# A change to a kernel

A Trainium2 kernel in raw Bass. Each change is traced through the code before it is run; then its result is given, and at the end why.

## The inputs

From the reference program:

~~~python
D_MODEL = 1024
BATCH = 1
SEQ = 512
DEPTH = 1
N_HEADS = 8
HEAD_DIM = 64
N_KV_GROUPS = 2
HEADS_PER_GROUP = N_HEADS // N_KV_GROUPS
ATTN_WIDTH = N_HEADS * HEAD_DIM
KV_WIDTH = N_KV_GROUPS * HEAD_DIM
CMP_BLOCK = 32
CMP_STRIDE = 16
CMP_HIDDEN = 128
SEL_BLOCK = 64
SEL_TOP = 16
WINDOW = 512
Q_CHUNK = 64
FORCE_BONUS = 1.0e4
NEG_INF = -1.0e30
CONV_CH = 512
CONV_WIDTH = 31
FFN_DIM = 2816
FFN_CONV_WIDTH = 3
NORM_EPS = 1e-6
IN_SIZES = (ATTN_WIDTH, KV_WIDTH, KV_WIDTH, KV_WIDTH, KV_WIDTH, KV_WIDTH, KV_WIDTH,
            3 * N_HEADS, 2 * CONV_CH, 2 * D_MODEL)
N_IN = sum(IN_SIZES)
MIX_WIDTH = D_MODEL
ATTN_HEAD_DIM = 64
ATTN_WIDTH_2 = MIX_WIDTH // 2
ATTN_HEADS = ATTN_WIDTH_2 // ATTN_HEAD_DIM
ATTN_KV_HEADS = ATTN_HEADS // 4
ATTN_KV_WIDTH = ATTN_KV_HEADS * ATTN_HEAD_DIM
WINDOW_2 = 128
ATTN_BLOCK = 128
HGRN_KEY_DIM = 128
HGRN_WIDTH = MIX_WIDTH - ATTN_WIDTH_2
HGRN_HEADS = HGRN_WIDTH // HGRN_KEY_DIM
HGRN_VAL_DIM = HGRN_WIDTH // HGRN_HEADS
N_MOD = 6
def setup_inputs(seed=0):
    out = dict(first_inputs(seed))
    for name, value in second_inputs(seed + 1).items():
        if name != "x":
            out[name + "_2"] = value
    return out
def setup_inputs(seed=0):
    import zlib
    import numpy as np
    out = dict(_drawn_inputs(seed))
    spreads = {}
    factors = {'cmp_pe_k': 8.0,
     'cmp_pe_v': 2.763,
     'conv_dw_b': 3.592,
     'conv_ln_g': 2.725,
     'conv_ln_b': 7.485,
     'ffn_dw_b': 3.975,
     'mix_norm_g_2': 4.079,
     'b_in_2': 3.925,
     'attn_sinks_2': 64.0,
     'attn_out_g_2': 23.265,
     'hgrn_lb_logits_2': 8.0,
     'hgrn_out_g_2': 7.863,
     'ffn_norm_g_2': 3.659,
     'conv_b_2': 26.377}
    for name, (base, spread) in spreads.items():
        noise = np.random.default_rng([zlib.crc32(name.encode()), seed]).standard_normal(out[name].shape)
        drawn = base * np.exp(spread * noise) if base else spread * noise
        out[name] = __import__('jax').numpy.asarray(drawn.astype(out[name].dtype))
    for name, factor in factors.items():
        out[name] = (out[name] * factor).astype(out[name].dtype)
    return out
~~~

## The kernel

This version passes the check below. Parts that the changes do not touch are left out, as marked.

~~~python
import numpy as np
import concourse.bass as bass
from concourse import mybir
from contextlib import ExitStack
F32 = mybir.dt.float32
F32R = mybir.dt.float32r
I32 = mybir.dt.int32
U8 = mybir.dt.uint8
ALU = mybir.AluOpType
ACT = mybir.ActivationFunctionType
AX = mybir.AxisListType
P = 128
D = 1024
T = 512
KD = D // P
QT = T // P
HEADS = 8
DH = 64
PAIRS = HEADS // 2
CMP_BLOCK, CMP_STRIDE = 32, 16
NCMP = (T - CMP_BLOCK) // CMP_STRIDE + 1
# ... lines 22 to 24 left out
FFN = 2816
FT = FFN // P
# ... lines 27 to 31 left out
HG = 4
NMOD = 6
LEVELS = [1, 2, 4, 8, 16, 32, 64]
S_CMP, S_Q, S_K, S_V, S_U, S_MERGE = 0, 2, 6, 8, 10, 18
# ... lines 36 to 42 stand in the diff
CHUNKS += [(b, (2 * c, 2 * c + 1), n) for n, b in enumerate(ALL[:-1]) for c in range(2)]
CHUNKS += [(256, (h,), len(ALL) - 1) for h in range(HG)]
# ... lines 45 to 50 stand in the diff
    return j + EARLY_CHUNKS if 0 <= j < len(CHUNKS) - EARLY_CHUNKS else None
def off_chunk_at(j):
# ... lines 53 to 58 left out
def small_rows():
    sizes = [("norm1_g", 8), ("norm2_g", 8), ("final_g", 8), ("mix_norm_g_2", 8), ("ffn_norm_g_2", 8),
# ... lines 61 to 67 stand in the diff
        where[name] = (at, n)
        at += n
    return where, at
def evacuations():
    bank, freed = {}, {}
    count = {"act": 0, "dve": 0}
    def out(s, who):
        count[who] += 1
        freed[s] = (who, count[who])
# ... lines 77 to 86 left out
    for s in range(S_END):
# ... lines 88 to 95 left out
        elif s < S_DOWN:
            out(s, "dve")
# ... lines 98 to 111 stand in the diff
            out(s, "dve")
        elif (s - S_DOWN2) % 6 >= 4:
            out(s, "dve")
    return bank, freed
def build(nc, a, out):
    where, n_small = small_rows()
    BANK, FREED = evacuations()
    NSM = (n_small + P - 1) // P
    ctx = ExitStack()
    with ctx:
        base = (nc.sbuf_base + 63) // 64 * 64
        end = nc.sbuf_usable_end
        offset = [base]
        def sb(name, shape, dtype=F32, at=None):
            size = int(np.prod(shape[1:])) * (1 if dtype == U8 else 4)
            if at is None:
                at = offset[0]
                offset[0] += (size + 31) // 32 * 32
            assert at + size <= end, (name, at, size, end)
            return nc.alloc_sbuf_tensor_at(name, list(shape), dtype, offset=at)
        def sem(name):
            return nc.alloc_semaphore(name)
        raw = [sb(f"raw{i}", [P, 2048]) for i in range(2)]
        w_hi = [sb(f"w_hi{i}", [P, 8, P], F32R) for i in range(4)]
        w_lo = [sb(f"w_lo{i}", [P, 8, P], F32R) for i in range(4)]
        xT = sb("xT", [P, KD, T])
        h_at = offset[0]
        h_hi = sb("h_hi", [P, KD, T], F32R)
        h_lo = sb("h_lo", [P, KD, T], F32R)
        ident = sb("ident", [P, P])
        ones = sb("ones", [P, P])
# ... lines 143 to 145 left out
        sq = sb("sq", [P, 2, T])
        hn = sb("hn", [P, 2, T])
        mod = sb("mod", [P, NMOD * KD])
        gain2 = sb("gain2", [P, 2, KD])
        cond = sb("cond", [P, KD])
# ... lines 151 to 155 left out
        gates = sb("gates", [P, QT, 24])
# ... lines 157 to 159 left out
        vN = sb("vN", [P, 2, QT, P])
        mg_at = offset[0]
        mg = sb("mg", [P, 2 * KD, T])
        w1 = [sb(f"w1_{n}", [P, CMP_BLOCK, P], at=mg_at + n * 16384) for n in range(2)]
# ... lines 164 to 168 left out
        wg_hi = sb("wg_hi", [P, KD, 24], F32R, at=acc_at + 5120)
        wg_lo = sb("wg_lo", [P, KD, 24], F32R, at=acc_at + 6144)
# ... lines 171 to 176 left out
        hc = sb("hc", [P, 3, 2, 2, 32])
# ... lines 178 to 184 left out
        blk = sb("blk", [P, 2, CMP_BLOCK, NCMP], at=sc_at + 8192)
# ... lines 186 to 194 left out
        top1 = offset[0]
        offset[0] = G0
        g_hi = sb("g_hi", [P, FT, T], F32R)
# ... lines 198 to 206 stand in the diff
        v2N = sb("v2N", [P, QT, P])
        hq = sb("hq", [P, HG, T])
# ... lines 209 to 213 left out
        iN = sb("iN", [P, QT, T])
        qd = sb("qd", [P, HG, T // 2])
        kd = sb("kd", [P, HG, T])
# ... lines 217 to 229 stand in the diff
        ps = [nc.alloc_psum_tensor(f"ps{i}", [P, 512], F32) for i in range(8)]
        raw_in = [sem(f"raw_in{i}") for i in range(2)]
# ... lines 232 to 238 stand in the diff
        squared, summed, rooted, inverted = sem("squared"), sem("summed"), sem("rooted"), sem("inverted")
        normed, n_hi, n_lo = sem("normed"), sem("n_hi"), sem("n_lo")
        blocks_ready, hid_done, hid_copied, gelu_parts, gelu_done = (
            sem("blocks_ready"), sem("hid_done"), sem("hid_copied"), sem("gelu_parts"), sem("gelu_done"))
        cmp_kv_done, cmp_kv_copied = sem("cmp_kv_done"), sem("cmp_kv_copied")
        wg_split_hi, wg_split, gate_done, gate_ready = sem("wg_split_hi"), sem("wg_split"), sem("gate_done"), sem("gate_ready")
        sig_ready, cbias_ready = sem("sig_ready"), sem("cbias_ready")
# ... lines 246 to 249 left out
        pc_copied, ps_copied, pw_copied = sem("pc_copied"), sem("ps_copied"), sem("pw_copied")
        pv_done, o_copied = sem("pv_done"), sem("o_copied")
        tap_done, ln_sum, ln_centred, ln_sq, ln_sqsum, ln_root, ln_norm, cv_ready, cv_hi_done, cv_lo_done = (
            sem("tap_done"), sem("ln_sum"), sem("ln_centred"), sem("ln_sq"), sem("ln_sqsum"), sem("ln_root"),
            sem("ln_norm"), sem("cv_ready"), sem("cv_hi_done"), sem("cv_lo_done"))
        att_hi_done, att_lo_done, gate_sig = sem("att_hi_done"), sem("att_lo_done"), sem("gate_sig")
        merged, m_hi, m_lo = sem("merged"), sem("m_hi"), sem("m_lo")
# ... lines 257 to 263 stand in the diff
            sem("f_ready"), sem("k_scaled"), sem("q_scaled"), sem("chunk_done"), sem("lvl_done"),
            sem("sel_done"), sem("off_copied"), sem("f_merged"), sem("g_merged"))
        setup2 = sem("setup2")
# ... lines 267 to 269 left out
        n2_sq, n2_sum, n2_root, n2_norm, n2_hi, n2_lo = (
            sem("n2_sq"), sem("n2_sum"), sem("n2_root"), sem("n2_norm"), sem("n2_hi"), sem("n2_lo"))
        av_done, av_copied, r_sq, r_sum, r_var, r_inv, r_root, r_norm, r_hi, r_lo, gate2_silu = (
            sem("av_done"), sem("av_copied"), sem("r_sq"), sem("r_sum"), sem("r_var"), sem("r_inv"), sem("r_root"),
# ... lines 274 to 279 stand in the diff
            return sm[:, at + i:at + i + n] if isinstance(i, int) else sm[:, bass.ds(i + at, n)]
        def k_tiles(w, rows_from, nk, c0, n=2 * P):
            return w[rows_from:rows_from + nk * P, bass.ds(c0, n)].rearrange("(k p) n -> p k n", p=P)
        def standard(w, c0, u, nk=KD, r0=0):
# ... lines 284 to 289 left out
        def paired_rows(w, c0, u, nk_dst=PAIRS, more=None):
# ... lines 291 to 351 left out
        def wait_bank(eng, s, shift=0):
            prev = max((t for t in range(s) if BANK[t] == BANK[s] and t in FREED), default=None)
            if prev is not None:
                who, n = FREED[prev]
                eng.wait_ge(freed[who], n + shift)
# ... lines 357 to 367 left out
        ITEMS = [(i, g, t) for i in range(PAIRS) for g in range(2) for t in range(QT)]
        NI = len(ITEMS)
        FIRST_KEYS = [max(0, t - 1) for t in range(QT)]
        def small_dmas(pool):
# ... lines 372 to 387 left out
                put(name, a[name].rearrange("(r c) -> r c", c=P))
# ... lines 389 to 395 stand in the diff
                put("attn_out_g_2", as_rows(a["attn_out_g_2"][:, g * 256:(g + 1) * 256], DH), g * DH, (g + 1) * DH)
                put("pe_k", a["cmp_pe_k"][0], g * DH, (g + 1) * DH)
# ... lines 398 to 400 left out
        def tables2(pool, link):
            pool.wait_ge(tile_done, S_FH)
            link(pool.memset(dist2[:, :], 0.0))
            link(pool.affine_select(out=dist2[:, :], in_=dist2[:, :], compare_op=ALU.is_ge, fill=MASKED,
                                    base=P, pattern=[[-1, 2 * P]], channel_multiplier=1))
            link(pool.affine_select(out=dist2[:, :], in_=dist2[:, :], compare_op=ALU.is_ge, fill=MASKED,
                                    base=-1, pattern=[[1, 2 * P]], channel_multiplier=-1))
# ... lines 408 to 431 stand in the diff
        def hgrn_pool(pool, lo):
            s = S_Q2
            pool.wait_ge(f_ready, 2 * HG)
# ... lines 435 to 455 left out
        def _(sp):
            for t in range(QT):
                sp.dma_start(x_in[:, t, :], a["x"][0, t * P:(t + 1) * P, :]).then_inc(x_loaded, 16)
            def unit(n):
                if n >= 2:
                    sp.wait_ge(lo_done, 2 * n - 2)
                for dst, src in LOADS[n]:
                    sp.dma_start(dst, src).then_inc(raw_in[n % 2], 16)
            unit(0)
            unit(1)
            for n, w in enumerate(("cmp_k_w1", "cmp_v_w1")):
# ... lines 467 to 504 stand in the diff
            with sp.Fori(0, FT // 2) as i:
                for half in range(2):
                    n = u0 + half
                    sp.wait_ge(lo_done, i * 4 + (2 * n - 2))
# ... lines 509 to 520 left out
            def link(ins):
                chain[0] += 1
                ins.then_inc(pool_chain, 1)
                pool.wait_ge(pool_chain, chain[0])
# ... lines 525 to 567 left out
        def _(act):
            chain = [0]
            def link(ins):
                chain[0] += 1
                ins.then_inc(act_chain, 1)
                act.wait_ge(act_chain, chain[0])
# ... lines 574 to 584 left out
            def evac(s, dst, func=ACT.Copy, src=None, **kw):
                act.wait_ge(tile_done, s + 1)
                act.activation(dst, ps[BANK[s]][:, :] if src is None else src, func, **kw).then_inc(freed["act"], 1)
# ... lines 588 to 623 left out
            for s in range(S_CMP, S_U):
# ... lines 625 to 627 left out
                if s < S_K:
                    evac(s, qT[:, s - S_Q, :], scale=-SCALE)
# ... lines 630 to 646 stand in the diff
                    act.activation(sgt[j % 2], ps[BANK[s]][:, :], ACT.Sigmoid).then_inc(freed["act"], 1)
# ... lines 648 to 754 left out
            def act_down(s0, norm):
                for n in range(25):
                    if n >= 5 and n % 6 in (5, 0):
                        square(norm, (n - 5) // 6 * 2 + (n % 6 == 0))
                    if n < 24:
# ... lines 760 to 787 stand in the diff
                    L = P if t == 0 else 2 * P
# ... lines 789 to 803 left out
                if c is not None:
# ... lines 805 to 810 left out
                    else:
                        dst, src = off[:, heads[0], 256:768], bank[:, :]
                    act.activation(dst, src, ACT.Copy).then_inc(off_copied, 1)
                hd = av_at(j - 1)
                if hd is not None:
# ... lines 816 to 821 stand in the diff
                n = gh_at(j)
                if n is not None:
# ... lines 824 to 862 left out
        def _(dve):
            chain = [0]
            def link(ins):
                chain[0] += 1
                ins.then_inc(dve_chain, 1)
                dve.wait_ge(dve_chain, chain[0])
# ... lines 869 to 915 left out
            for n in range(2):
# ... lines 917 to 919 left out
                for half in range(2):
                    b = blk[:, n, half * 16:(half + 1) * 16, :]
                    tok = src[:, half * 16:half * 16 + NCMP * CMP_STRIDE].rearrange("p (m i) -> p i m", i=CMP_STRIDE)
# ... lines 923 to 934 stand in the diff
            def glu(n):
                s = S_U + n // 2 * 4 + n % 2
                dve.wait_ge(freed["act"], FREED[s + 2][1])
# ... lines 938 to 946 left out
            for g in range(2):
# ... lines 948 to 953 left out
                link(dve.tensor_reduce(low, x, AX.X, ALU.min))
                dve.tensor_tensor(x, x, low.unsqueeze(2).to_broadcast([P, 16, NCMP]), ALU.subtract).then_inc(cx_ready, 1)
# ... lines 956 to 962 stand in the diff
                                       gc, ALU.mult))
                link(dve.tensor_tensor(x, x, r.unsqueeze(2).to_broadcast([P, 16, NCMP]), ALU.mult))
# ... lines 965 to 1046 left out
            for m in range(KD + 1):
                if m < KD:
# ... lines 1049 to 1053 left out
                    dve.wait_ge(freed["dve"], FREED[s][1])
                    dve.tensor_tensor(mg[:, m, :], mg[:, m, :], mg[:, KD + m, :], ALU.add).then_inc(merged, 1)
                if m:
# ... lines 1057 to 1066 stand in the diff
                wide = FT if second else 2 * FT
                per = 2 if second else 4
                dve.sem_inc(g_lo_done, 2)
                with dve.Fori(0, FT // 2) as i:
                    for j in range(4):
# ... lines 1072 to 1082 left out
                        dve.scalar_tensor_tensor(out=u[:, t, 1:T], in0=src[:, 0:T - 1], scalar=col(wname, m + wide),
                                                 in1=u[:, t, 1:T], op0=ALU.mult, op1=ALU.add).then_inc(tap1_done, 1)
# ... lines 1085 to 1090 stand in the diff
                            dve.sem_inc(prod_done, 1)
                        else:
# ... lines 1093 to 1095 left out
                    for t in range(2):
                        k = i * 2 + t
                        dve.wait_ge(g_hi_done, i * 2 + (second * FT + t + 1))
# ... lines 1099 to 1114 stand in the diff
                dve.wait_ge(freed["act"], FREED[S_FH + h][1])
                dve.tensor_scalar(hf[:, h, :], hf[:, h, :], lower[:, 3, h:h + 1], lower[:, 2, h:h + 1],
# ... lines 1117 to 1130 stand in the diff
                if n:
                    dve.wait_ge(lvl_done, n)
                dst = qd[:, :, :].rearrange("p h t -> p (h t)").rearrange("p (m c) -> p m c", c=b)
# ... lines 1134 to 1143 left out
            def take_scores(c):
                kind, heads, n = CHUNKS[c]
                if n is not None and kind > 64:
# ... lines 1147 to 1159 stand in the diff
                if nxt is not None and nxt != CHUNKS[c][2]:
                    if nxt:
                        merge_decays(nxt - 1)
# ... lines 1163 to 1171 stand in the diff
                    h = i + 4 * g
                    L = P if t == 0 else 2 * P
# ... lines 1174 to 1207 left out
                dve.scalar_tensor_tensor(out=q2T[:, i, :], in0=q2T[:, i, :], scalar=col("attn_out_g_2", i),
                                         in1=rstd[:, :], op0=ALU.mult, op1=ALU.mult).then_inc(n2_norm, 1)
# ... lines 1210 to 1235 left out
        def _(pe):
            def split_product(out_ap, w, wl, x, xl, first, last):
                pe.matmul(out_ap, w, x, start=first, stop=False)
                pe.matmul(out_ap, w, xl, start=False, stop=False)
                return pe.matmul(out_ap, wl, x, start=False, stop=last)
            def tile(s, x, xl, k0=0, first=True, last=True, part=(0, None), ready=None, signal=True):
                nk = DEPTH_OF[s]
                lo_k, hi_k = part[0], nk if part[1] is None else part[1]
                if lo_k == 0:
                    pe.wait_ge(lo_done, s + 1)
                    if first:
                        wait_bank(pe, s)
                for k in range(lo_k, hi_k):
                    if ready is not None:
                        pe.wait_ge(ready[0], ready[1] + k0 + k + 1)
                    ins = split_product(ps[BANK[s]][:, :], w_hi[s % 4][:, k, :], w_lo[s % 4][:, k, :],
# ... lines 1252 to 1266 stand in the diff
            def norm_sums(n):
# ... lines 1268 to 1282 left out
            pe.wait_ge(x_copied, KD)
# ... lines 1284 to 1307 stand in the diff
                    for g in range(2):
                        pe.matmul(ps[5][g * DH:(g + 1) * DH, 0:NCMP], w2[:, 0, :], hc[:, 2, 0, g, 0:NCMP],
# ... lines 1310 to 1314 left out
                if s == S_U + 3:
                    pe.wait_ge(cmp_kv_copied, 1)
                    pe.wait_ge(freed["act"], FREED[S_U - 1][1])
                    for g in range(2):
                        for t in range(QT):
                            for i in range(PAIRS):
                                n = (t * PAIRS + i) * 32
                                ins = pe.matmul(ps[4 + g][:, n:n + NCMP], qT[g * DH:(g + 1) * DH, i, t * P:(t + 1) * P],
# ... lines 1323 to 1329 stand in the diff
                    i, g, t = ITEMS[j]
# ... lines 1331 to 1373 left out
            for c in range(CC):
                pe.wait_ge(ln_sq, c + 1)
                pe.matmul(ps[5][:, :], ones[:, :], sq[:, c % 2, :], start=c == 0, stop=c == CC - 1).then_inc(ln_sqsum, 1)
            for s in range(S_ATTN + 1, S_CONV):
                tile(s, att_hi, att_lo)
# ... lines 1379 to 1398 stand in the diff
                with pe.Fori(0, FT // 2) as i:
                    for j in range(4):
                        s = s0 + j
                        pe.wait_ge(lo_done, i * 4 + (s + 1))
                        pe.wait_ge(freed["dve"], i * 4 + (FREED[s][1] - 4))
                        for k in range(KD):
# ... lines 1405 to 1412 stand in the diff
                for n in range(24):
                    k0, nk = PARTS[n // 2 % 3]
                    if n >= 6 and n % 6 in (0, 1):
                        norm_sum(norm, (n // 6 - 1) * 2 + n % 6)
# ... lines 1417 to 1430 stand in the diff
                if c >= 2:
                    if c - 2 < N_SEL:
                        pe.wait_ge(sel_done, c - 1)
# ... lines 1434 to 1458 left out
                if c + 1 == len(CHUNKS) or CHUNKS[c + 1][2] != n:
# ... lines 1460 to 1472 stand in the diff
                    L = P if t == 0 else 2 * P
# ... lines 1474 to 1566 left out
~~~

## The check

Each version is built for the chip and then run in the instruction-level simulator with its race detector on. The run must end, and the outputs must be finite and agree with the reference within bounds. A version can fail by a data race, a semaphore race, a deadlock, NaN or inf, wrong values, a read of memory that it has not written, or a refusal by the build. The simulator fills memory that was never written with NaN and refuses most reads of bytes that still belong to an earlier tile.

## Change 1, to the kernel above

~~~diff
--- before.py
+++ after.py
@@ -36,7 +36,8 @@
 S_ATTN, S_CONV, S_OUT, S_UP, S_DOWN = 34, 42, 50, 58, 102
 S_FH, S_QH, S_IH, S_Q2, S_KV2, S_GH = 126, 130, 134, 138, 142, 144
 S_OUT2, S_UP2, S_DOWN2, S_END = 148, 156, 200, 224
-ADA_EARLY = 4
+ADA_EARLY = 6
+ADA_UP = FT
 ALL = LEVELS + [128, 256]
 GELU_C = 0.7978845608028654
 CHUNKS = [(1, (h,), None) for h in range(HG)]
@@ -45,6 +46,7 @@
 N_SEL = HG + 2 * len(LEVELS)
 CHUNK_BANK = [3, 7]
 R_BANK = 1
+V_BANK = [2, 4, 2, 4, 5]
 OFF_AT = {(0, 1): 0, (2, 3): 128, (0, 2): 256, (0, 3): 384, (1, 2): 512, (1, 3): 640}
 EARLY_CHUNKS = S_GH - S_Q2
 def chunk_at(j):
@@ -61,7 +63,7 @@
              ("final_norm_g_2", 8), ("c_2", 8), ("conv_dw_b", 4), ("conv_ln_g", 4), ("conv_ln_b", 4),
              ("ada_b_2", 48), ("hgrn_out_g_2", 4), ("hgrn_lb_logits_2", 8), ("conv_dw_w", 124),
              ("ffn_dw_w", 132), ("ffn_dw_b", 44), ("conv_w_2", 66), ("conv_b_2", 22),
-             ("bq", 4), ("attn_out_g_2", 4), ("bk", 1), ("bqh", 4), ("bfh", 4), ("bgh", 4),
+             ("bq", 4), ("attn_out_g_2", 4), ("bk", 1), ("bv", 1), ("bqh", 4), ("bfh", 4), ("bih", 4), ("bgh", 4),
              ("pe_k", 32), ("pe_v", 32)]
     at, where = 0, {}
     for name, n in sizes:
@@ -98,14 +100,6 @@
         elif s < S_FH:
             if (s - S_DOWN) % 6 >= 4:
                 out(s, "dve")
-        elif s < S_IH:
-            out(s, "act")
-        elif s < S_Q2:
-            out(s, "dve")
-        elif s < S_KV2 + 1:
-            out(s, "act")
-        elif s < S_GH:
-            out(s, "dve")
         elif s < S_OUT2:
             out(s, "act")
         elif s < S_DOWN2:
@@ -198,9 +192,10 @@
         g_lo = sb("g_lo", [P, FT, T], F32R)
         ada_at = offset[0]
         ada = [sb(f"ada{n}", [P, KD, P], at=ada_at + 4096 * n) for n in range(2)]
+        ada_sum = [sb(f"ada_sum{n}", [P, P], at=ada_at + 8192 + 512 * n) for n in range(2)]
         ua = sq
         uv = hn
-        assert max(top1, ada_at + 8192) <= end
+        assert max(top1, ada_at + 9216) <= end
         offset[0] = G0
         q2T = sb("q2T", [P, PAIRS, T])
         k2T = sb("k2T", [P, T])
@@ -217,13 +212,12 @@
         hs = sb("hs", [P, HG, T])
         off_at = offset[0]
         off = sb("off", [P, HG, 768])
-        mask = sb("mask", [P, len(LEVELS), T], U8)
-        eye8 = sb("eye8", [P, T], U8)
+        mask = sb("mask", [P, len(LEVELS), DH], U8)
+        eye8 = sb("eye8", [P, P], U8)
         dist2 = sb("dist2", [P, 2 * P])
-        brow = sb("brow", [P, 640])
         sc2 = sb("sc2", [P, 2, 2 * P])
         pT2 = sb("pT2", [P, 2, 2 * P])
-        msk_f = sb("msk_f", [P, T], at=off_at)
+        msk_f = sb("msk_f", [P, P], at=off_at)
         assert offset[0] <= end, (offset[0], end)
         offset[0] = G0
         y_out = sb("y_out", [P, QT, D])
@@ -232,7 +226,7 @@
         hi_done, lo_done, tile_done = sem("hi_done"), sem("lo_done"), sem("tile_done")
         freed = {"act": sem("freed_by_act"), "dve": sem("freed_by_dve")}
         x_loaded, small_loaded, w1_loaded, wg_loaded = sem("x_loaded"), sem("small_loaded"), sem("w1_loaded"), sem("wg_loaded")
-        misc_loaded, brow_loaded = sem("misc_loaded"), sem("brow_loaded")
+        misc_loaded = sem("misc_loaded")
         consts = sem("consts")
         x_turned, x_copied = sem("x_turned"), sem("x_copied")
         small_turned, small_ready = sem("small_turned"), sem("small_ready")
@@ -257,7 +251,7 @@
         biased, tap1_done, silu_done, prod_done, g_hi_done, g_lo_done = (
             sem("biased"), sem("tap1_done"), sem("silu_done"), sem("prod_done"), sem("g_hi_done"), sem("g_lo_done"))
         ada_in = [sem(f"ada_in{i}") for i in range(2)]
-        ada_done, ada_ready, cond_ready, mod_ready = sem("ada_done"), sem("ada_ready"), sem("cond_ready"), sem("mod_ready")
+        ada_scaled, ada_summed, ada_done, cond_ready = sem("ada_scaled"), sem("ada_summed"), sem("ada_done"), sem("cond_ready")
         x2_ready = sem("x2_ready")
         lb_max, lb_exp, lb_ready = sem("lb_max"), sem("lb_exp"), sem("lb_ready")
         f_ready, k_scaled, q_scaled, chunk_done, lvl_done, sel_done, off_copied, f_merged, g_merged = (
@@ -274,6 +268,9 @@
             sem("r_norm"), sem("r_hi"), sem("r_lo"), sem("gate2_silu"))
         y_ready, y_turned, stored = sem("y_ready"), sem("y_turned"), sem("stored")
         y_copied = [sem("y_copied_act"), sem("y_copied_dve")]
+        v_turned, v_copied, hid_rows, hid_turned, sig_turned = (
+            sem("v_turned"), sem("v_copied"), sem("hid_rows"), sem("hid_turned"), sem("sig_turned"))
+        values_turned, values_copied = sem("values_turned"), sem("values_copied")
         act_chain, dve_chain, pool_chain = sem("act_chain"), sem("dve_chain"), sem("pool_chain")
         def col(name, i=0, n=1):
             at = where[name][0]
@@ -389,7 +386,8 @@
             for name in ("conv_dw_w", "ffn_dw_w", "conv_w_2"):
                 put(name, as_rows(a[name][0], P))
             b = a["b_in_2"]
-            for name, c0, c1 in (("bk", 512, 640), ("bqh", 768, 1280), ("bfh", 1280, 1792), ("bgh", 2304, 2816)):
+            for name, c0, c1 in (("bk", 512, 640), ("bv", 640, 768), ("bqh", 768, 1280), ("bfh", 1280, 1792),
+                                 ("bih", 1792, 2304), ("bgh", 2304, 2816)):
                 put(name, as_rows(b[:, c0:c1], P))
             for g in range(2):
                 put("bq", as_rows(b[:, g * 256:(g + 1) * 256], DH), g * DH, (g + 1) * DH)
@@ -408,24 +406,19 @@
             link(pool.memset(hg[:, :, :], 1.0))
             link(pool.memset(kd[:, :, :], 0.0))
             link(pool.memset(hs[:, :, :], 0.0))
-            rep = T // P
-            def as_mask(dst, n):
-                link(pool.tensor_copy(dst, msk_f[:, 0:n]))
             link(pool.memset(msk_f[:, :], 0.0))
-            link(pool.affine_select(out=msk_f[:, :].rearrange("p (r c) -> p r c", r=rep),
-                                    in_=msk_f[:, :].rearrange("p (r c) -> p r c", r=rep),
-                                    compare_op=ALU.not_equal, fill=1.0, base=0, pattern=[[0, rep], [-1, P]],
-                                    channel_multiplier=1))
-            as_mask(eye8[:, :], T)
+            link(pool.affine_select(out=msk_f[:, :], in_=msk_f[:, :], compare_op=ALU.not_equal, fill=1.0, base=0,
+                                    pattern=[[-1, P]], channel_multiplier=1))
+            link(pool.tensor_copy(eye8[:, :], msk_f[:, :]))
             for n, b in enumerate(LEVELS):
                 nb = P // (2 * b)
-                v = msk_f[:, :].rearrange("p (r m c) -> p r m c", r=8, m=nb)
-                link(pool.memset(msk_f[:, :], 1.0))
+                v = msk_f[:, 0:DH].rearrange("p (m c) -> p m c", m=nb)
+                link(pool.memset(msk_f[:, 0:DH], 1.0))
                 link(pool.affine_select(out=v, in_=v, compare_op=ALU.is_ge, fill=0.0, base=0,
-                                        pattern=[[0, 8], [-2 * b, nb], [0, b]], channel_multiplier=1))
+                                        pattern=[[-2 * b, nb], [0, b]], channel_multiplier=1))
                 link(pool.affine_select(out=v, in_=v, compare_op=ALU.is_ge, fill=0.0, base=b - 1,
-                                        pattern=[[0, 8], [2 * b, nb], [0, b]], channel_multiplier=-1))
-                as_mask(mask[:, n, :], T)
+                                        pattern=[[2 * b, nb], [0, b]], channel_multiplier=-1))
+                link(pool.tensor_copy(mask[:, n, :], msk_f[:, 0:DH]))
             pool.memset(msk_f[:, 0:1], 0.0).then_inc(setup2, 1)
         def pairs_of(x, b):
             return x[:, :, :].rearrange("p h t -> p (h t)").rearrange("p (m e c) -> p m e c", e=2, c=b)
@@ -467,38 +460,42 @@
                 for g in range(2):
                     sp.dma_start(w1[n][g * DH:(g + 1) * DH, :, :],
                                  a[w][0].rearrange("(i d) n -> d i n", d=DH)).then_inc(w1_loaded, 16)
-            last = S_OUT // 2
-            for n in range(2, last):
+            def ada_load(n, c0=None, count=None):
+                if n >= 2:
+                    sp.wait_ge(ada_summed, n - 1 if count is None else count)
+                sp.dma_start(ada[n % 2][:, :, :],
+                             k_tiles(a["ada_w_2"][0], 0, KD, n * P if c0 is None else c0, P)).then_inc(ada_in[n % 2], 16)
+            for n in range(2, S_OUT // 2 + 1):
                 unit(n)
-            def ada_load(n, count=None, c0=None):
-                if count is None:
-                    if n >= 2:
-                        sp.wait_ge(ada_done, n - 1)
-                    c0 = n * P
-                else:
-                    sp.wait_ge(ada_done, count)
-                sp.dma_start(ada[n % 2][:, :, :], k_tiles(a["ada_w_2"][0], 0, KD, c0, P)).then_inc(ada_in[n % 2], 16)
-            for n in range(S_OUT // 2, S_UP // 2):
+            sp.wait_ge(tile_done, S_CONV)
+            for n in range(2):
+                ada_load(n)
+            for n in range(S_OUT // 2 + 1, S_OUT // 2 + 4):
                 unit(n)
-            sp.wait_ge(m_lo, KD)
+            for n in range(3):
+                ada_load(2 * n + 2)
+                unit(S_UP // 2 + n)
+                ada_load(2 * n + 3)
+            unit(S_UP // 2 + 3)
             w = a["ffn_w_up"][0]
-            u0 = S_UP // 2
-            for n in range(2):
-                ada_load(2 * n)
-                ada_load(2 * n + 1)
-                unit(u0 + 2 * n)
-                unit(u0 + 2 * n + 1)
             with sp.Fori(0, FT // 2 - 2) as i:
                 for half in range(2):
-                    for n in ((0, 1, 2), (3,))[half]:
-                        ada_load(n, i * 4 + (ADA_EARLY + n - 1), i * (4 * P) + (ADA_EARLY + n) * P)
-                    n = u0 + 4 + half
+                    n = S_UP // 2 + 4 + half
                     sp.wait_ge(lo_done, i * 4 + (2 * n - 2))
                     sp.dma_start(raw[n % 2][:, :].rearrange("p (k n) -> p k n", k=KD),
                                  k_tiles(w, 0, KD, i * 256 + (512 + half * FFN))).then_inc(raw_in[n % 2], 16)
-            for n in range(NMOD * KD - 8, NMOD * KD):
-                ada_load(n)
-            for n in range(S_DOWN // 2, S_UP2 // 2):
+                    n = ADA_EARLY + 2 + half
+                    ada_load(n, i * 256 + n * P, i * 2 + (n - 1))
+            n = ADA_EARLY + ADA_UP - 2
+            for m in range(4):
+                unit(S_DOWN // 2 + m)
+                ada_load(n + m)
+            for m in range(24):
+                if m % 2:
+                    unit((S_DOWN + 7 + m) // 2)
+                if n + 4 + m < NMOD * KD:
+                    ada_load(n + 4 + m)
+            for n in range((S_FH + 8) // 2, S_UP2 // 2):
                 unit(n)
             w = a["w_up_2"][0]
             u0 = S_UP2 // 2
@@ -630,17 +627,22 @@
                 elif s < S_V:
                     evac(s, kT[:, s - S_K, :])
                 else:
-                    evac(s, vN[:, s - S_V, :, :].rearrange("p t n -> p (t n)"))
-            act.wait_ge(gelu_parts, 1)
-            act.activation(hc[:, 1, :, :, 0:NCMP], hc[:, 1, :, :, 0:NCMP], ACT.Tanh).then_inc(gelu_done, 1)
+                    evac(s, sq[:, s - S_V, :])
             act.wait_ge(gate_done, 1)
-            act.activation(gates[:, :, :].rearrange("p t n -> p (t n)"), ps[2][:, 0:QT * 24],
-                           ACT.Sigmoid).then_inc(gate_ready, 1)
+            act.activation(hn[0:24, 0, :], ps[2][0:24, :], ACT.Sigmoid).then_inc(gate_ready, 1)
+            for n in range(2):
+                act.wait_ge(v_turned, n + 1)
+                act.activation(vN[:, n, :, :].rearrange("p t n -> p (t n)"), ps[6 + n][:, :], ACT.Copy).then_inc(v_copied, 1)
             for s in range(S_U, S_MERGE):
                 hi(s + 4)
                 n = s - S_U
                 if n % 4 >= 2:
                     j = n // 4 * 2 + n % 2
+                    if j == 0:
+                        act.wait_ge(gelu_parts, 1)
+                        act.activation(hc[:, 1, :, :, 0:NCMP], hc[:, 1, :, :, 0:NCMP], ACT.Tanh).then_inc(gelu_done, 1)
+                        act.wait_ge(sig_turned, 1)
+                        act.wait_ge(hid_turned, 1)
                     if j >= 2:
                         act.wait_ge(freed["dve"], FREED[S_U + (n // 4 - 1) * 4 + n % 2][1])
                     act.wait_ge(tile_done, s + 1)
@@ -760,28 +762,29 @@
                         hi(s0 + n + 4)
             ffn_act(S_UP, 0)
             act_down(S_DOWN, 2)
-            act.wait_ge(tile_done, S_FH)
-            for c0, c1, at in ((640, 768, 0), (1792, 2304, P)):
-                act.dma_start(brow[:, at:at + c1 - c0],
-                              a["b_in_2"][:, c0:c1].to_broadcast([P, c1 - c0])).then_inc(brow_loaded, 16)
             root(2)
             for k in range(KD):
                 square(3, k)
             root(3)
             norm_hi(3)
+            def stage_values(n, s, bias, c):
+                if n >= 2:
+                    act.wait_ge(values_turned, n - 1)
+                evac(s, sq[:, n % 2, :], ACT.Identity, bias=col(bias, c))
             for s in range(S_FH, S_GH):
                 hi(s + 4)
-                bank = ps[BANK[s]][:, :]
                 if s < S_QH:
                     evac(s, hf[:, s - S_FH, :], ACT.Sigmoid, bias=col("bfh", s - S_FH))
                 elif s < S_IH:
                     evac(s, hq[:, s - S_QH, :], ACT.Silu, bias=col("bqh", s - S_QH))
                 elif s < S_Q2:
-                    pass
+                    stage_values(s - S_IH, s, "bih", s - S_IH)
                 elif s < S_KV2:
                     evac(s, q2T[:, s - S_Q2, :], ACT.Identity, scale=-SCALE, bias=nq_bias[:, s - S_Q2:s - S_Q2 + 1])
                 elif s == S_KV2:
                     evac(s, k2T[:, :], ACT.Identity, bias=col("bk"))
+                else:
+                    stage_values(HG, s, "bv", 0)
             for j in range(NI + 2):
                 if j < NI:
                     i, g, t = ITEMS[j]
@@ -816,6 +819,7 @@
                     act.wait_ge(av_done, hd + 1)
                     act.activation(hq[:, hd, :], ps[CHUNK_BANK[hd % 2]][:, :], ACT.Copy).then_inc(av_copied, 1)
                     act.wait_ge(av_copied, hd + 1)
+                    act.wait_ge(values_turned, HG + 1)
                     if hd >= 2:
                         act.wait_ge(r_sum, hd - 1)
                     act.activation(sq[:, hd % 2, :], hq[:, hd, :], ACT.Square).then_inc(r_sq, 1)
@@ -923,12 +927,14 @@
                     ins = dve.tensor_tensor(b, tok, pe_v[:, half * 16:(half + 1) * 16].unsqueeze(2)
                                             .to_broadcast([P, 16, NCMP]), ALU.add)
                 ins.then_inc(freed["dve"], 1)
-            dve.wait_ge(hid_done, 2)
+            dve.wait_ge(hid_done, 1)
             H = lambda n: hc[:, n, :, :, 0:NCMP]
             for g in range(2):
-                ins = dve.tensor_copy(hc[:, 0, :, g, 0:NCMP],
-                                      ps[3 + g][:, 0:64].rearrange("p (n m) -> p n m", n=2)[:, :, 0:NCMP])
-            link(ins)
+                dve.tensor_copy(hn[0:NCMP, 1, g * 256:(g + 1) * 256], ps[3 + g][0:NCMP, 0:256]).then_inc(hid_rows, 1)
+            dve.wait_ge(sig_turned, 1)
+            dve.tensor_copy(gates[:, :, :].rearrange("p t n -> p (t n)"), ps[2][:, 0:QT * 24]).then_inc(sig_ready, 1)
+            dve.wait_ge(hid_turned, 1)
+            link(dve.tensor_copy(H(0), ps[4][:, 0:128].rearrange("p (g n m) -> p n g m", n=2, g=2)[:, :, :, 0:NCMP]))
             link(dve.tensor_tensor(H(1), H(0), H(0), ALU.mult))
             link(dve.tensor_scalar(H(1), H(1), 0.044715 * GELU_C, GELU_C, ALU.mult, ALU.add))
             dve.tensor_tensor(H(1), H(1), H(0), ALU.mult).then_inc(gelu_parts, 1)
@@ -956,7 +962,7 @@
                 dve.wait_ge(cexp_done, g + 1)
                 link(dve.tensor_reduce(low, x, AX.X, ALU.add))
                 link(dve.reciprocal(low, low))
-                dve.wait_ge(gate_ready, 1)
+                dve.wait_ge(sig_ready, 1)
                 r = stat[:, 48:64]
                 gc = gates[:, :, 12 * g:12 * g + 12].rearrange("p t (i c) -> p t i c", c=3)[:, :, :, 0]
                 link(dve.tensor_tensor(r.rearrange("p (t i) -> p t i", t=QT), low.rearrange("p (t i) -> p t i", t=QT),
@@ -1057,10 +1063,24 @@
                     dve.wait_ge(m_hi, m)
                     dve.tensor_tensor(h_lo[:, m - 1, :], mg[:, m - 1, :], h_hi[:, m - 1, :].bitcast(F32),
                                       ALU.subtract).then_inc(m_lo, 1)
+            def ada_reduce(n, loaded, i=None):
+                buf = n % 2
+                count = lambda v: v if i is None else i * 2 + v
+                dve.wait_ge(ada_in[buf], loaded)
+                dve.tensor_tensor(ada[buf][:, :, :], ada[buf][:, :, :],
+                                  cond[:, :].unsqueeze(2).to_broadcast([P, KD, P]), ALU.mult).then_inc(ada_scaled, 1)
+                dve.wait_ge(ada_scaled, count(n + 1))
+                if n >= 2:
+                    dve.wait_ge(ada_done, count(n - 1))
+                dve.tensor_reduce(ada_sum[buf][:, :], ada[buf][:, :, :].rearrange("p k n -> p n k"), AX.X,
+                                  ALU.add).then_inc(ada_summed, 1)
+            dve.wait_ge(cond_ready, 1)
             for k in range(KD):
                 s = S_OUT + k
                 dve.wait_ge(tile_done, s + 1)
                 dve.tensor_tensor(xT[:, k, :], ps[BANK[s]][:, :], xT[:, k, :], ALU.add).then_inc(freed["dve"], 1)
+                if k < ADA_EARLY:
+                    ada_reduce(k, 16 * (k // 2 + 1))
             norm(1, lambda k: col("norm2_g", k))
             def ffn_dve(s0, second):
                 wname = "conv_w_2" if second else "ffn_dw_w"
@@ -1085,6 +1105,8 @@
                         dve.wait_ge(tap1_done, n)
                         dve.scalar_tensor_tensor(out=u[:, t, 2:T], in0=src[:, 0:T - 2], scalar=col(wname, m),
                                                  in1=u[:, t, 2:T], op0=ALU.mult, op1=ALU.add).then_inc(freed["dve"], 1)
+                        if j == 1 and not second:
+                            ada_reduce(ADA_EARLY, i * 16 + 16 * (ADA_EARLY // 2 + 1), i)
                     for t in range(2):
                         if second:
                             dve.wait_ge(freed["dve"], i * 4 + (FREED[s0][1] + 2 + t))
@@ -1099,16 +1121,23 @@
                         dve.tensor_tensor(g_lo[:, bass.ds(k, 1), :].rearrange("p a n -> p (a n)"), uv[:, t, :],
                                           g_hi[:, bass.ds(k, 1), :].rearrange("p a n -> p (a n)").bitcast(F32),
                                           ALU.subtract).then_inc(g_lo_done, 1)
+                    if not second:
+                        ada_reduce(ADA_EARLY + 1, i * 16 + 16 * (ADA_EARLY // 2 + 1), i)
             ffn_dve(S_UP, 0)
+            for n in range(24):
+                if n % 6 >= 4:
+                    k = n // 6 * 2 + n % 2
+                    dve.wait_ge(tile_done, S_DOWN + n + 1)
+                    dve.tensor_tensor(xT[:, k, :], ps[BANK[S_DOWN + n]][:, :], xT[:, k, :],
+                                      ALU.add).then_inc(freed["dve"], 1)
+                m = ADA_EARLY + ADA_UP + n
+                if m < NMOD * KD:
+                    ada_reduce(m, 16 * (m // 2 + 1))
             dve.wait_ge(ada_done, NMOD * KD)
             link(dve.tensor_tensor(mod[:, :], ps[6][:, 0:NMOD * KD], col("ada_b_2", 0, NMOD * KD), ALU.add))
             for n, (name, c) in enumerate((("mix_norm_g_2", KD), ("ffn_norm_g_2", 4 * KD))):
                 link(dve.tensor_scalar(gain2[:, n, :], mod[:, c:c + KD], 1.0, None, ALU.add))
                 link(dve.tensor_tensor(gain2[:, n, :], gain2[:, n, :], col(name, 0, KD), ALU.mult))
-            for k in range(KD):
-                s = S_DOWN + k // 2 * 6 + 4 + k % 2
-                dve.wait_ge(tile_done, s + 1)
-                dve.tensor_tensor(xT[:, k, :], ps[BANK[s]][:, :], xT[:, k, :], ALU.add).then_inc(freed["dve"], 1)
             norm(2, lambda k: col("final_g", k))
             norm(3, lambda k: gain2[:, 0, k:k + 1], lambda k: mod[:, k:k + 1])
             for h in range(HG):
@@ -1117,14 +1146,11 @@
                                   ALU.mult, ALU.add).then_inc(f_ready, 1)
                 dve.wait_ge(f_ready, 2 * h + 1)
                 dve.tensor_scalar(hk[:, h, :], hf[:, h, :], -1.0, 1.0, ALU.mult, ALU.add).then_inc(f_ready, 1)
-            dve.wait_ge(brow_loaded, 32)
-            def biased_rows(s, dst, b0):
-                dve.wait_ge(tile_done, s + 1)
-                dve.tensor_tensor(dst, ps[BANK[s]][:, :].rearrange("p (t n) -> p t n", t=QT),
-                                  brow[:, b0:b0 + P].unsqueeze(1).to_broadcast([P, QT, P]),
-                                  ALU.add).then_inc(freed["dve"], 1)
-            for h in range(HG):
-                biased_rows(S_IH + h, iN[:, :, h * P:(h + 1) * P], P + h * P)
+            def take_values(n, dst):
+                dve.wait_ge(values_turned, n + 1)
+                dve.tensor_copy(dst, ps[V_BANK[n]][:, :].rearrange("p (t n) -> p t n", t=QT)).then_inc(values_copied, 1)
+            for h in range(HG - 1):
+                take_values(h, iN[:, :, h * P:(h + 1) * P])
             dve.wait_ge(freed["act"], FREED[S_QH + 3][1])
             def scale_queries(n):
                 b = ALL[n]
@@ -1147,13 +1173,18 @@
                     return
                 dve.wait_ge(chunk_done, c + 1)
                 if n is None:
-                    dve.copy_predicated(hs[:, heads[0], :], eye8[:, :], ps[CHUNK_BANK[c % 2]][:, :]).then_inc(sel_done, 1)
+                    in_tiles = lambda x: x.rearrange("p (t n) -> p t n", t=QT)
+                    dve.copy_predicated(in_tiles(hs[:, heads[0], :]), eye8[:, :].unsqueeze(1).to_broadcast([P, QT, P]),
+                                        in_tiles(ps[CHUNK_BANK[c % 2]][:, :])).then_inc(sel_done, 1)
                 else:
                     half = HG * T // (2 * kind) // 2
                     m0 = half * (heads[0] // 2)
-                    sel = lambda x: x.rearrange("p (m c) -> p m c", c=kind)
-                    dve.copy_predicated(pairs_of(hs, kind)[:, m0:m0 + half, 1, :], sel(mask[:, n, :]),
-                                        sel(ps[CHUNK_BANK[c % 2]][:, :])).then_inc(sel_done, 1)
+                    by_tile = lambda x: x.rearrange("p (r m) c -> p r m c", m=DH // kind)
+                    sel = mask[:, n, :].rearrange("p (m c) -> p m c", c=kind).unsqueeze(1)
+                    dve.copy_predicated(by_tile(pairs_of(hs, kind)[:, m0:m0 + half, 1, :]),
+                                        sel.to_broadcast([P, T // DH, DH // kind, kind]),
+                                        by_tile(ps[CHUNK_BANK[c % 2]][:, :].rearrange("p (m c) -> p m c", c=kind)))\
+                       .then_inc(sel_done, 1)
             def hgrn_step(c):
                 take_scores(c)
                 nxt = CHUNKS[c + 1][2] if c + 1 < len(CHUNKS) else None
@@ -1163,9 +1194,10 @@
                     scale_queries(nxt)
             dve.wait_ge(setup2, 1)
             for s in range(S_Q2, S_GH):
-                if s == S_KV2 + 1:
-                    biased_rows(s, v2N[:, :, :], 0)
+                if s == S_Q2:
+                    take_values(HG - 1, iN[:, :, (HG - 1) * P:HG * P])
                 hgrn_step(s - S_Q2)
+            take_values(HG, v2N[:, :, :])
             for j in range(NI + 1):
                 if j < NI:
                     i, g, t = ITEMS[j]
@@ -1252,15 +1284,6 @@
                                         x[:, k0 + k, :], xl[:, k0 + k, :], first and k == 0, last and k == nk - 1)
                 if hi_k == nk and signal:
                     ins.then_inc(tile_done, 1)
-            def rows_tile(s):
-                pe.wait_ge(lo_done, s + 1)
-                wait_bank(pe, s)
-                for t in range(QT):
-                    for k in range(KD):
-                        ins = split_product(ps[BANK[s]][:, t * P:(t + 1) * P], h_hi[:, k, t * P:(t + 1) * P],
-                                            h_lo[:, k, t * P:(t + 1) * P], w_hi[s % 4][:, k, :], w_lo[s % 4][:, k, :],
-                                            k == 0, k == KD - 1)
-                ins.then_inc(tile_done, 1)
             def norm_sum(n, k):
                 pe.wait_ge(squared, SQ_BASE[n] + k + 1)
                 pe.matmul(ps[7][:, :], ones[:, :], sq[:, k % 2, :], start=k == 0, stop=k == KD - 1).then_inc(summed, 1)
@@ -1284,24 +1307,39 @@
             for s in range(S_CMP, S_V):
                 tile(s, h_hi, h_lo, ready=(n_lo, 0) if s == 0 else None)
             for s in range(S_V, S_U):
-                rows_tile(s)
+                tile(s, h_hi, h_lo)
             pe.wait_ge(wg_split, 1)
-            for t in range(QT):
-                for k in range(KD):
-                    ins = split_product(ps[2][:, t * 24:(t + 1) * 24], h_hi[:, k, t * P:(t + 1) * P],
-                                        h_lo[:, k, t * P:(t + 1) * P], wg_hi[:, k, :], wg_lo[:, k, :],
-                                        k == 0, k == KD - 1)
+            for k in range(KD):
+                ins = split_product(ps[2][0:24, :], wg_hi[:, k, :], wg_lo[:, k, :], h_hi[:, k, :], h_lo[:, k, :],
+                                    k == 0, k == KD - 1)
             ins.then_inc(gate_done, 1)
+            for n in range(2):
+                pe.wait_ge(freed["act"], FREED[S_V + n][1])
+                for t in range(QT):
+                    ins = pe.transpose(ps[6 + n][:, t * P:(t + 1) * P], sq[:, n, t * P:(t + 1) * P], ident[:, :])
+                ins.then_inc(v_turned, 1)
             pe.wait_ge(w1_loaded, 64)
             pe.wait_ge(freed["dve"], FREED[1][1])
             for g in range(2):
                 for n in range(2):
                     for m in range(CMP_BLOCK):
-                        ins = pe.matmul(ps[3 + g][:, n * 32:n * 32 + NCMP], w1[n][g * DH:(g + 1) * DH, m, :],
-                                        blk[g * DH:(g + 1) * DH, n, m, :], start=m == 0, stop=m == CMP_BLOCK - 1)
-                ins.then_inc(hid_done, 1)
+                        ins = pe.matmul(ps[3 + g][0:NCMP, n * P:(n + 1) * P], blk[g * DH:(g + 1) * DH, n, m, :],
+                                        w1[n][g * DH:(g + 1) * DH, m, :], start=m == 0, stop=m == CMP_BLOCK - 1)
+            ins.then_inc(hid_done, 1)
+            pe.wait_ge(gate_ready, 1)
+            for t in range(QT):
+                ins = pe.transpose(ps[2][:, t * 24:(t + 1) * 24], hn[0:24, 0, t * P:(t + 1) * P], ident[0:24, 0:24])
+            ins.then_inc(sig_turned, 1)
             for s in range(S_U, S_MERGE):
+                if s == S_U + 2:
+                    pe.wait_ge(v_copied, 2)
                 tile(s, h_hi, h_lo)
+                if s == S_U:
+                    pe.wait_ge(hid_rows, 2)
+                    for m in range(4):
+                        ins = pe.transpose(ps[4][:, m * 32:m * 32 + NCMP], hn[0:NCMP, 1, m * P:(m + 1) * P],
+                                           ident[0:NCMP, 0:NCMP])
+                    ins.then_inc(hid_turned, 1)
                 if s == S_U + 1:
                     pe.wait_ge(hid_copied, 1)
                     pe.wait_ge(misc_loaded, 48)
@@ -1323,7 +1361,7 @@
                                                 kcT[g * DH:(g + 1) * DH, 0:NCMP], start=True, stop=True)
                         ins.then_inc(cqk_done, 1)
             pe.wait_ge(cx_ready, 2)
-            pe.wait_ge(gate_ready, 1)
+            pe.wait_ge(sig_ready, 1)
             pe.wait_ge(freed["act"], FREED[S_MERGE - 1][1])
             for j in range(NI + 2):
                 if j < NI:
@@ -1379,20 +1417,17 @@
             for s in range(S_CONV, S_OUT):
                 tile(s, cv_hi, cv_lo, ready=(cv_lo_done, 0) if s == S_CONV else None)
             def ada_tile(n, buf, count):
-                pe.wait_ge(ada_in[buf], count)
-                for k in range(KD):
-                    ins = pe.matmul(ps[6][:, bass.ds(n, 1)] if not isinstance(n, int) else ps[6][:, n:n + 1],
-                                    ada[buf][:, k, :], cond[:, k:k + 1], start=k == 0, stop=k == KD - 1)
-                ins.then_inc(ada_done, 1)
+                pe.wait_ge(ada_summed, count)
+                pe.matmul(ps[6][:, bass.ds(n, 1)] if not isinstance(n, int) else ps[6][:, n:n + 1],
+                          ada_sum[buf][:, :], ones[:, 0:1], start=True, stop=True).then_inc(ada_done, 1)
             for s in range(S_OUT, S_UP):
                 tile(s, h_hi, h_lo, ready=(m_lo, 0) if s == S_OUT else None)
                 if s > S_OUT:
                     norm_sum(1, s - S_OUT - 1)
+                n = s - S_OUT - 2
+                if 0 <= n < ADA_EARLY - 1:
+                    ada_tile(n, n % 2, n + 1)
             norm_sum(1, KD - 1)
-            pe.wait_ge(cond_ready, 1)
-            pe.wait_ge(ps_copied, NI)
-            for n in range(ADA_EARLY):
-                ada_tile(n, n % 2, 16 * (n // 2 + 1))
             def ffn_pe(s0, norm):
                 for k in range(KD):
                     pe.wait_ge(n_lo, HN_BASE[norm] + k + 1)
@@ -1405,8 +1440,9 @@
                             ins = split_product(ps[BANK[s]][:, :], w_hi[s % 4][:, k, :], w_lo[s % 4][:, k, :],
                                                 h_hi[:, k, :], h_lo[:, k, :], k == 0, k == KD - 1)
                         ins.then_inc(tile_done, 1)
-                        if norm == 1:
-                            ada_tile(i * 4 + (ADA_EARLY + j), j % 2, i * 32 + 16 * ((ADA_EARLY + j) // 2 + 1))
+                        if norm == 1 and j % 2:
+                            n = ADA_EARLY - 1 + j // 2
+                            ada_tile(i * 2 + n, n % 2, i * 2 + (n + 1))
             ffn_pe(S_UP, 1)
             def down(s0, second):
                 norm = 5 if second else 2
@@ -1417,14 +1453,26 @@
                     s = s0 + n
                     tile(s, g_hi, g_lo, k0, first=n // 2 % 3 == 0, last=n // 2 % 3 == 2,
                          ready=(g_lo_done, second * (FT + 2) + 2) if n in (0, 2, 4) else None)
+                    m = ADA_EARLY + ADA_UP - 2 + n
+                    if not second and n and m < NMOD * KD:
+                        ada_tile(m, m % 2, m + 1)
                 for k in range(KD - 2, KD):
                     norm_sum(norm, k)
             down(S_DOWN, 0)
             norm_sums(3)
             for s in range(S_FH, S_IH):
                 tile(s, h_hi, h_lo, ready=(n_lo, HN_BASE[3]) if s == S_FH else None)
-            for s in range(S_IH, S_Q2):
-                rows_tile(s)
+            def turn_values(n):
+                pe.wait_ge(freed["act"], FREED[S_IH + n if n < HG else S_KV2 + 1][1])
+                if n >= 2:
+                    pe.wait_ge(values_copied, n - 1)
+                for t in range(QT):
+                    ins = pe.transpose(ps[V_BANK[n]][:, t * P:(t + 1) * P], sq[:, n % 2, t * P:(t + 1) * P], ident[:, :])
+                ins.then_inc(values_turned, 1)
+            for n in range(HG):
+                tile(S_IH + n, h_hi, h_lo)
+                if n:
+                    turn_values(n - 1)
             def chunk(c):
                 kind, heads, n = CHUNKS[c]
                 bank = ps[CHUNK_BANK[c % 2]]
@@ -1460,13 +1508,12 @@
                     pe.wait_ge(chunk_done, c + 1)
                     pe.sem_inc(lvl_done, 1)
             for s in range(S_Q2, S_GH):
-                if s <= S_KV2:
-                    tile(s, h_hi, h_lo)
-                else:
-                    rows_tile(s)
+                tile(s, h_hi, h_lo)
+                if s == S_Q2:
+                    turn_values(HG - 1)
                 chunk(s - S_Q2)
-            pe.wait_ge(freed["act"], FREED[S_KV2][1])
-            pe.wait_ge(freed["dve"], FREED[S_KV2 + 1][1])
+            turn_values(HG)
+            pe.wait_ge(values_copied, HG + 1)
             for j in range(NI + 2):
                 if j < NI:
                     i, g, t = ITEMS[j]
~~~

### Trace

1. Hunks in order.
- Constants: `ADA_EARLY = 6`, `ADA_UP = FT` (22), `V_BANK = [2, 4, 2, 4, 5]`; rows `bv`, `bih` join the small table.
- `evacuations`: S_FH to S_OUT2 is all "act".
- Buffers: `ada_sum` (two of 512 bytes) at `ada_at + 8192`; `mask`, `eye8`, `msk_f` shrink; `brow` goes.
- Semaphores: `brow_loaded`, `ada_ready`, `mod_ready` go; `ada_scaled`, `ada_summed`, `v_turned`, `v_copied`, `hid_rows`, `hid_turned`, `sig_turned`, `values_turned`, `values_copied` come.
- Pool: masks are built with 64 columns, `eye8` with 128.
- SP: the order of ada loads against weight units.
- ACT: S_V tiles go to `sq`; gates go to `hn[0:24, 0, :]`; vN comes from banks 6 and 7; Tanh moves inside the S_U loop at `j == 0`; `stage_values`; a wait before squaring.
- DVE: hidden rows go to `hn[0:NCMP, 1, :]`; gates copy; H(0) from bank 4; `ada_reduce`; DOWN adds; `take_values`; broadcast predicates.
- PE: `rows_tile` goes; transposes for V, gates, hidden and second-half values; `ada_tile` becomes one matmul on `ada_sum`.

2. Ada counts. Do the reduced columns, loads and matmuls stay paired? `ada_reduce` runs 0..5 in OUT, two per trip of 11 (6..27), then 28..47 in DOWN: 48 in all. PE: OUT gives `ada_tile` 0..4 (s = 52..56); trips give `n = 5` and 6 plus 2i, so 5..26; DOWN, n = 1..21, gives 27..47. Also 48, so `dve.wait_ge(ada_done, NMOD * KD)` can be met.

3. Loads. SP issues 0, 1, then 2..7 in three rounds; nine trips give 8..25; `n = 26`, four give 26..29, and m = 0..17 gives 30..47. Column 6 reads buffer 0 after `i * 16 + 16 * 4` = 64, which is loads 0, 2, 4, 6: agrees. A load waits `ada_summed` n-1, so the reduce of column n-2 has finished reading that buffer. In trip 0, load 8 waits 0*2 + 7: right.

4. Does `ada_sum[buf]` get overwritten before PE reads it? Column 2 waits `ada_done` 1, which is tile 0. In a trip, reduce 6 waits i*2 + 5, which is tile 4. These close. In trip 0, PE issues `ada_tile(5)` after j = 1's tile, while DVE's reduce of 6 needs `ada_done` 5, tiles 0..4, already issued in OUT. No cycle there.

5. Predicates. For b = 1: 512 pairs in a half, split r = 8, m = 64, c = 1; the mask is 64 columns broadcast over 8. For b = 64: half 8, m = 1, r = 8. Shapes agree. A 128-token tile contributes 64/b pairs of b columns, 64 columns, so the mask's period is right.

6. Values in the second half. Staging 2 waits `values_turned` 1; turn n waits `values_copied` n-1, so bank 2 is reused after copy 0. PE emits turn 0 after tile S_IH + 1, turn 3 after tile S_Q2, turn 4 after the loop. DVE takes 0..2 first, takes 3 at S_Q2 and 4 afterwards. ACT's staging 2 needs turn 0, which PE issues before tile S_IH + 2. No cycle is seen. Whether banks 2, 4 and 5 clash with weight tiles depends on `BANK`, which is left out.

7. First-half attention values. ACT evacuates S_V, S_V+1 to `sq`; PE transposes to banks 6 and 7 after `freed["act"]`; ACT copies after `v_turned`. ACT's sigmoid of the gates waits `gate_done`, issued on PE before the V transposes. PE waits `gate_ready` later for `sig_turned`. These run forwards.

8. Hidden path, with numbers: S_U = 10, tiles 10..17. PE order: hidden matmuls, `hid_done`; gate transposes, `sig_turned`; tile 10; `pe.wait_ge(hid_rows, 2)`, four transposes into bank 4, `hid_turned`; tile 11; then at `s == S_U + 1`, `pe.wait_ge(hid_copied, 1)` and the matmuls that read `w2` and `hc[:, 2, 0, g, 0:NCMP]`; only then tile 12. DVE: `hid_rows`, gates copy, H(0) from bank 4, H(1), `gelu_parts`. That all advances as far as `gelu_parts`.

9. Does ACT reach the Tanh? Its new place is in `for s in range(S_U, S_MERGE)`, under `if n % 4 >= 2`, `if j == 0`. The first s with n % 4 >= 2 is s = 12. Each trip begins with `hi(s + 4)`: hi(14) at s = 10, hi(15) at s = 11, hi(16) at s = 12. The Tanh stands behind hi(16) in ACT's program.

10. What does hi(16) need? Its body is left out. `tile` reads `w_hi[s % 4]`, and there are four buffers; 16 % 4 = 0 and 12 % 4 = 0, so the round into slot 0 for tile 16 overwrites the weights of tile 12. It has to be ordered after tile 12 has read them, by `tile_done` 13 or something that follows it. No event that PE issues before tile 12 can give that order. Likewise hi(14) and hi(15) need tiles 10 and 11, which do complete.

11. Does tile 12 need the Tanh? It is behind PE's `hid_copied` wait. The increment of `hid_copied` is in left-out DVE lines. Its matmul consumes `hc[:, 2]`, the GELU result; the Tanh over `hc[:, 1]`, signalled by `gelu_done`, is the only printed activation feeding it, and PE waits for nothing else but `misc_loaded` there. So `hid_copied` must follow `gelu_done`. The Trainium skill says ScalarE's queue is strict FIFO and that MATMULs start and complete in program order, so neither engine can step past the blocked instruction.

12. The loop is therefore: ACT's hi(16) awaits tile 12; PE's tile 12 is behind `hid_copied`; `hid_copied` awaits `gelu_done`; `gelu_done` is behind hi(16). Before the change the Tanh preceded the loop, after hi(13) at most, and PE issued `hid_done` before tile 10, so the loop did not exist. The new waits on `sig_turned` and `hid_turned` add nothing to the cycle; both are met by then.

13. Could another fault come earlier? New operands before this point: transposes of `hn[0:24]` with `ident[0:24, 0:24]` and of `hn[0:NCMP]` with a 31-square identity are consistent; DVE and ACT reads of PSUM are one tensor input each. `hid_done` is now incremented once and awaited at 1. `ada_sum` grows the overlay by 1024 bytes; its total cannot be formed from the printed lines. Nothing here fails before step 12.

14. Weighing: the cycle of step 12 holds on every schedule, and rests on two left-out bodies whose order the data forces (slot 0 of `w_hi`, and `hc[:, 2]`). Bank clashes in step 6 would come much later. The forecast is that ACT, PE and DVE stop around tile 12 and the run does not end.

Verdict before the run: it deadlocks (chance of passing: 7 in 100).

### Result

The version deadlocked.

~~~text
DeadlockException: Deadlock detected!
simulate(): machine quiescent with 25 timeline(s) still parked — deadlock:
  core 0 I-1089: parked on SemWait { wait: SyncWait { sync_type: semaphore, id: 104, ant_name: Some("tile_done"), wait_mode: sem_ge_imm, wait_value: Some(13), wait_reg: None }, receive_overhead_ns: 8 }
  core 0 I-171: parked on SemWait { wait: SyncWait { sync_type: semaphore, id: 103, ant_name: Some("lo_done"), wait_mode: sem_ge_imm, wait_value: Some(18), wait_reg: None }, receive_overhead_ns: 0 }
  core 0 I-2673: parked on SemWait { wait: SyncWait { sync_type: semaphore, id: 128, ant_name: Some("gelu_done"), wait_mode: sem_ge_imm, wait_value: Some(1), wait_reg: None }, receive_overhead_ns: 7 }
  core 0 I-5263: parked on SemWait { wait: SyncWait { sync_type: semaphore, id: 126, ant_name: Some("hid_copied"), wait_mode: sem_ge_imm, wait_value: Some(1), wait_reg: None }, receive_overhead_ns: 12 }
[cut]
~~~

## Trying a fix

Steps 8 to 12 found this loop. `tile_done` 13 is the wait they give `hi(16)`, ahead of the Tanh; `gelu_done` 1 and `hid_copied` 1 are its other links. The repair puts the Tanh before `hi(16)`. `lo_done` 18 is unit 9's wait; the list is cut.

~~~diff
--- before.py
+++ after.py
@@ -635,4 +635,7 @@
                 act.activation(vN[:, n, :, :].rearrange("p t n -> p (t n)"), ps[6 + n][:, :], ACT.Copy).then_inc(v_copied, 1)
             for s in range(S_U, S_MERGE):
+                if s == S_U + 2:
+                    act.wait_ge(gelu_parts, 1)
+                    act.activation(hc[:, 1, :, :, 0:NCMP], hc[:, 1, :, :, 0:NCMP], ACT.Tanh).then_inc(gelu_done, 1)
                 hi(s + 4)
                 n = s - S_U
@@ -640,6 +643,4 @@
                     j = n // 4 * 2 + n % 2
                     if j == 0:
-                        act.wait_ge(gelu_parts, 1)
-                        act.activation(hc[:, 1, :, :, 0:NCMP], hc[:, 1, :, :, 0:NCMP], ACT.Tanh).then_inc(gelu_done, 1)
                         act.wait_ge(sig_turned, 1)
                         act.wait_ge(hid_turned, 1)
~~~

The Tanh now needs only `gelu_parts`, which follows the transposes after tile 10; `hi(14)` and `hi(15)` before it need tiles 10 and 11. PE can then pass `hid_copied` and run tile 12, which releases `hi(16)`. The waits before `sgt` is written stay. No count or space changes. The remaining risk is what the deadlock hid: bank clashes with left-out `BANK` values, and the overlay of `ada_sum`. A pass is more likely than not. Chance of passing: 77 in 100.

The patched version passed the check.

The run confirms that the moved Tanh ends the deadlock; it does not test `hi`, whose body is left out, alone, and the patched version was not run on a chip. The patch cures the fault and gives up only the issue of `hi(16)` ahead of the Tanh. Its old place would not do: there it stood ahead of the sigmoid that signals `gate_ready`, for which PE waits before tile 10 and the transposes that `gelu_parts` needs, so that would be another loop of waits. "`lo_done` 18 is unit 9's wait" is false: `2 * n - 2` is 18 for unit 10.

## Why change 1 failed

The rule is that work on an in-order engine must not stand behind a wait which its own result has to release. It comes from the code's waits and the message; the Trainium skill states strict FIFO for ScalarE. Before the change the Tanh preceded the loop, so no weight preparation of the loop stood ahead of it. The same ring would hang a chip (not run).

The trace in hindsight. The forecast was right, by the right cause. Steps 9 to 12 decided it. Recounted: 48 ada columns, reduces 0 to 47, loads to 47, tiles 0 to 47; S_U = 10, slot 16 % 4 = 0; NCMP = 31; `ada_sum` 1024 bytes. Steps 10 and 11 rested on the left-out body of `hi` and the left-out increment of `hid_copied`; the message agrees with both. The bank doubt of step 6 rests on the left-out `BANK`; the patched version keeps those lines and passed, so the simulator raised nothing there, which settles nothing about the chip. The run showed no second fault.

To carry over. When work is moved behind other waits on the same in-order engine, check what releases each of those waits, and whether that itself needs the moved result. Here the wait was that of a weight preparation several tiles ahead, and the tile it waited for stood behind a wait for the Tanh's result.
